# A change to a kernel

A Trainium2 kernel in Tile. Each change is traced through the code before it is run; then its result is given, and at the end why.

## The inputs

From the reference program:

~~~python
D_MODEL = 2048
BATCH = 1
SEQ = 512
DEPTH = 2
N_META = 16
CHUNK = 128
SUB = 16
EPS = 1e-6
RET_HEADS = 8
RET_DK = 128
RET_DV = 256
RET_QK = RET_HEADS * RET_DK
RET_W = RET_HEADS * RET_DV
ROPE_BASE = 10000.0
S5_W = 1024
S5_GH = 16
S5_G = S5_W // S5_GH
S5_P = 64
DT_MIN = 1e-3
DT_MAX = 1e-1
GLA_HEADS = 4
GLA_DK = 256
GLA_DV = 512
GLA_QK = GLA_HEADS * GLA_DK
GLA_W = GLA_HEADS * GLA_DV
GLA_RANK = 16
GLA_TAU = 16.0
IN_AB = 2 * RET_QK + 2 * RET_W + 2 * S5_W
OUT_AB = RET_W + S5_W
IN_C = 2 * GLA_QK + 2 * GLA_W + GLA_RANK
N_EVEN = (DEPTH + 1) // 2
N_ODD = DEPTH // 2
kernel_name = "hybrid_retention_s5_gla_meta"
_drawn_inputs = setup_inputs
def setup_inputs(seed: int = 0) -> dict:
    key = jax.random.key(seed)
    ks = jax.random.split(key, 24)
    f32 = jnp.float32
    def nrm(k, shape, scale):
        return jax.random.normal(k, shape, f32) * scale
    return {
        "x": nrm(ks[0], (BATCH, SEQ, D_MODEL), 1.0),
        "meta": nrm(ks[1], (N_META, D_MODEL), 1.0),
        "norm_ab_w": 1.0 + nrm(ks[2], (N_EVEN, D_MODEL), 0.02),
        "w_in_ab": nrm(ks[3], (N_EVEN, D_MODEL, IN_AB), D_MODEL ** -0.5),
        "ret_norm_w": 1.0 + nrm(ks[4], (N_EVEN, RET_W), 0.02),
        "s5_lam_re": -0.5 + nrm(ks[5], (N_EVEN, S5_G, S5_P), 0.01),
        "s5_lam_im": math.pi * jnp.arange(S5_P, dtype=f32) + nrm(ks[6], (N_EVEN, S5_G, S5_P), 0.01),
        "s5_log_dt": jax.random.uniform(ks[7], (N_EVEN, S5_G), f32, math.log(DT_MIN), math.log(DT_MAX)),
        "s5_b_re": nrm(ks[8], (N_EVEN, S5_G, S5_P, S5_GH), (2 * S5_GH) ** -0.5),
        "s5_b_im": nrm(ks[9], (N_EVEN, S5_G, S5_P, S5_GH), (2 * S5_GH) ** -0.5),
        "s5_c_re": nrm(ks[10], (N_EVEN, S5_G, S5_GH, S5_P), S5_P ** -0.5),
        "s5_c_im": nrm(ks[11], (N_EVEN, S5_G, S5_GH, S5_P), S5_P ** -0.5),
        "s5_d": nrm(ks[12], (N_EVEN, S5_W), 1.0),
        "s5_w_glu": nrm(ks[13], (N_EVEN, S5_W, S5_W), S5_W ** -0.5),
        "w_out_ab": nrm(ks[14], (N_EVEN, OUT_AB, D_MODEL), OUT_AB ** -0.5),
        "norm_c_w": 1.0 + nrm(ks[15], (N_ODD, D_MODEL), 0.02),
        "w_in_c": nrm(ks[16], (N_ODD, D_MODEL, IN_C), D_MODEL ** -0.5),
        "gla_w_gate": nrm(ks[17], (N_ODD, GLA_RANK, GLA_QK), GLA_RANK ** -0.5),
        "gla_b_gate": nrm(ks[18], (N_ODD, GLA_QK), 0.1),
        "gla_norm_w": 1.0 + nrm(ks[19], (N_ODD, GLA_W), 0.02),
        "w_out_c": nrm(ks[20], (N_ODD, GLA_W, D_MODEL), GLA_W ** -0.5),
        "final_norm_w": 1.0 + nrm(ks[21], (D_MODEL,), 0.02),
    }
def setup_inputs(seed=0):
    import zlib
    import numpy as np
    out = dict(_drawn_inputs(seed))
    spreads = {}
    factors = {'ret_norm_w': 5.05,
     's5_lam_re': 64.0,
     's5_lam_im': 38.4,
     's5_log_dt': 38.736,
     's5_b_re': 54.208,
     's5_b_im': 53.624,
     's5_c_re': 54.256,
     's5_c_im': 54.384,
     'norm_c_w': 2.833,
     'gla_b_gate': 2.754,
     'gla_norm_w': 18.443,
     'final_norm_w': 7.649}
    for name, (base, spread) in spreads.items():
        noise = np.random.default_rng([zlib.crc32(name.encode()), seed]).standard_normal(out[name].shape)
        drawn = base * np.exp(spread * noise) if base else spread * noise
        out[name] = __import__('jax').numpy.asarray(drawn.astype(out[name].dtype))
    for name, factor in factors.items():
        out[name] = (out[name] * factor).astype(out[name].dtype)
    return out
~~~

## The kernel

This version passes the check below. Parts that the changes do not touch are left out, as marked.

~~~python
import math
from contextlib import ExitStack
import numpy as np
import concourse.bass as bass
import concourse.tile as tile
from concourse import mybir
from concourse._compat import with_exitstack
F32 = mybir.dt.float32
F32R = mybir.dt.float32r
I32 = mybir.dt.int32
AF = mybir.ActivationFunctionType
ALU = mybir.AluOpType
AX = mybir.AxisListType
PSUM = bass.MemoryType.PSUM
DRAM = bass.MemoryType.DRAM
P = 128
D = 2048
KT = D // P
META = 16
SEQ = 512
L = META + SEQ
HALF = L // 2
NCH = SEQ // P
EPS = 1e-6
RH, RDK, RDV = 8, 128, 256
GH, GDK, GDV = 4, 256, 512
NG, GC, NP = 64, 16, 64
T = 8
NC8 = L // T
NPAIR = NG // 2
C_Q, C_K, C_V, C_ZA, C_U, C_ZB = 0, 1024, 2048, 4096, 6144, 7168
D_Q, D_K, D_V, D_Z, D_G = 0, 1024, 2048, 4096, 6144
GR = 16
MAGIC = 12582912.0
# ... lines 35 to 48 left out
    kdec = np.exp(lg[None, :] * (P - 1.0 - i[:, None])) * sc
# ... lines 50 to 66 left out
def tile_hybrid(ctx: ExitStack, tc: tile.TileContext, d: dict, out: bass.AP, dbg=None):
    nc = tc.nc
    V, A, PE, G = nc.vector, nc.scalar, nc.tensor, nc.gpsimd
# ... lines 70 to 72 left out
    cpool = es(tc.tile_pool(name="cpool", bufs=1, side="left"))
    wpool = es(tc.tile_pool(name="wpool", bufs=3, side="left"))
    xpool = es(tc.tile_pool(name="xpool", bufs=1, side="left"))
    dpool = es(tc.tile_pool(name="dpool", bufs=1, space=DRAM))
    psm = es(tc.tile_pool(name="psm", bufs=2, space=PSUM))
    psx = es(tc.tile_pool(name="psx", bufs=4, space=PSUM))
    def mx(name):
        return psx.tile([P, 512], F32, name=name, tag="mx")
    def tap(key, src, row0=None, n=None):
        if dbg is not None and key in dbg:
            dst = dbg[key]
            dma(dst if row0 is None else dst[row0:row0 + n], src)
    cst = cpool.tile([P, P + GC], F32, name="cst")
    ident = cst[:, :P]
    hmask = cst[:, P:P + GC]
    NV = 64
    voff = {}
    wv0 = cpool.tile([P, KT], F32, name="wv0")
    wv = cpool.tile([P, NV], F32, name="wv")
    def vec(nm, k):
        if nm == "norm_ab_w":
            return wv0[:, k:k + 1]
        return wv[:, voff[nm] + k:voff[nm] + k + 1]
    rb = cpool.tile([P, L], F32, name="rb")
    zcol = cpool.tile([P, 1], F32, name="zcol")
    V.memset(zcol, 0.0)
    def rsqrt(pool, ms, shape, np_, tag):
        v = pool.tile(shape, F32, name="rs_v", tag=tag + "v")
        V.tensor_scalar(v[:np_], ms, EPS, None, op0=ALU.add)
        y = pool.tile(shape, F32, name="rs_y", tag=tag + "y", bufs=2)
        V.tensor_scalar(y.bitcast(I32)[:np_], v.bitcast(I32)[:np_], -0.5, 1597463007.0, op0=ALU.mult, op1=ALU.add)
        for _ in range(3):
            t = pool.tile(shape, F32, name="rs_t", tag=tag + "t")
            V.scalar_tensor_tensor(t[:np_], y[:np_], -0.5, y[:np_], op0=ALU.mult, op1=ALU.mult)
            V.tensor_tensor(t[:np_], t[:np_], v[:np_], op=ALU.mult)
            y2 = pool.tile(shape, F32, name="rs_y", tag=tag + "y", bufs=2)
# ... lines 109 to 111 left out
    WPRI = 3000
    def panel_steps(res, wsrc, row0, col, xs, tok0=0, x0=None):
        nk = len(xs)
        x0 = tok0 if x0 is None else x0
        at = psm.tile([P, 2, 512], F32, name="acc", tag="mm")
# ... lines 117 to 122 left out
        CK = 4
        def load(kc):
            with tc.high_priority(offset=WPRI):
                wr = wpool.tile([P, CK, P], F32, name="wr")
                r = row0 + kc * CK * P
                dma(wr, wsrc[r:r + CK * P, col:col + P].rearrange("(k p) m -> p k m", p=P))
                wh = wpool.tile([P, CK, P], F32R, name="wh")
                wl = wpool.tile([P, CK, P], F32R, name="wl")
                A.copy(wh, wr)
                V.tensor_tensor(wl, wr, wh.bitcast(F32), op=ALU.subtract)
            return wh, wl
# ... lines 134 to 143 left out
        res.append(acc)
    def panel(*a, **kw):
        res = []
        for _ in panel_steps(res, *a, **kw):
            pass
        return res[0]
    def panel_pair(a, b):
        res = [], []
        for _ in zip(panel_steps(res[0], *a), panel_steps(res[1], *b), strict=True):
            pass
        return res[0][0], res[1][0]
    def early():
        return tc.high_priority(offset=WPRI)
    def halves(ap):
        return ap.rearrange("p (a b) -> p a b", a=2)
    xhl = [(xpool.tile([P, L], F32R, name=f"xh{k}"), xpool.tile([P, L], F32R, name=f"xl{k}")) for k in range(KT)]
    xT_d = dpool.tile([KT, P, L], F32, name="xT_d")
    NB = 6
    TB = L // NB
    r0a_cm = tc.tile_pool(name="r0a", bufs=1, side="right")
    r0a = r0a_cm.__enter__()
    cst0 = r0a.tile([P, 2 * L + RH * P + 3 * RH + P], F32, name="cst0")
# ... lines 166 to 169 left out
    kinv, kdec, kdecm = (cst0[:, o0 + j * RH:o0 + (j + 1) * RH] for j in range(3))
    causal = cst0[:, o0 + 3 * RH:o0 + 3 * RH + P]
    p0_cm = tc.tile_pool(name="p0", bufs=1, side="left")
    p0 = p0_cm.__enter__()
    vrow0 = p0.tile([KT, P], F32, name="vrow0")
    A.dma_start(vrow0, d["norm_ab_w"].rearrange("o (k p) -> (o k) p", p=P))
    vrows = p0.tile([NV, P], F32, name="vrows")
# ... lines 177 to 180 left out
        src = d[nm]
# ... lines 182 to 186 left out
    xt = [p0.tile([TB, D], F32, name="xt", tag="xt", bufs=6) for t in range(NB)]
    NS = 2
    with tc.high_priority(offset=10 * WPRI):
# ... lines 190 to 202 left out
    ssq = cpool.tile([TB, NB], F32, name="ssq")
    for k in range(KT):
        for hf in range(2):
# ... lines 206 to 213 left out
            raw = p0.tile([P, HALF], F32, name="raw", tag="raw", bufs=8)
# ... lines 215 to 222 left out
    for t in range(NB):
        junk = p0.tile([TB, D], F32, name="junk", tag="junk", bufs=2)
# ... lines 225 to 231 left out
    for t in range(NB):
        rsb = p0.tile([TB, P], F32, name="rsb", tag="rsb", bufs=2)
# ... lines 234 to 238 left out
    s5p_cm = tc.tile_pool(name="s5p", bufs=1, side="left")
    s5p = s5p_cm.__enter__()
    s5a_cm = tc.tile_pool(name="s5a", bufs=1, side="left")
# ... lines 242 to 247 left out
    u_d = dpool.tile([NG * GC, T, NC8], F32, name="u_d")
    k_d = dpool.tile([8, P, 8, T * GC], F32, name="k_d")
    y_d = dpool.tile([8, P, 8, NC8], F32, name="y_d")
    ca_d = dpool.tile([8, 2, NP, 2, 4, T * GC], F32, name="ca_d")
    x_d = dpool.tile([8, 2, NP, 2, 4, NC8], F32, name="x_d")
    yg_d = dpool.tile([8, P, L], F32, name="yg_d")
    U = s5a.tile([P, NG, NC8], F32, name="U")
    St = s5a.tile([P, 2, NPAIR, NC8], F32, name="St")
    def u_out(m, acc):
        ut = r0a.tile([P, T, NC8], F32, name="ut", tag="vf", bufs=3)
# ... lines 258 to 271 left out
    sb_cm = tc.tile_pool(name="sb", bufs=1, side="right")
    sb = sb_cm.__enter__()
    af = sb.tile([P, 4, NPAIR], F32, name="af")
    pw = sb.tile([P, T + 1, 2, NPAIR], F32, name="pw")
    A2 = s5p.tile([P, 2, 2, NPAIR], F32, name="A2")
    bb = [sb.tile([P, NPAIR, GC], F32, name=f"bb{j}") for j in range(2)]
    CT = [sb.tile([P, NPAIR, GC], F32, name=f"CT{j}") for j in range(2)]
    NQ = 32
    cnt = [0]
    def sm(shape=None, dt=F32):
        cnt[0] += 1
        return sd.tile(shape or [NQ, P], dt, name="z", tag="z", bufs=12)
    sd_cm = tc.tile_pool(name="sd", bufs=1, side="right")
    sd = sd_cm.__enter__()
    lr = sd.tile([NQ, P], F32, name="lr")
    li = sd.tile([NQ, P], F32, name="li")
    ld = sd.tile([NQ, 2], F32, name="ld")
    dma(lr, d["s5_lam_re"][0].rearrange("(r g) p -> r (g p)", g=2))
    dma(li, d["s5_lam_im"][0].rearrange("(r g) p -> r (g p)", g=2))
    dma(ld, d["s5_log_dt"][0].rearrange("(r g) -> r g", g=2))
    def ts(o, i, s1, s2, op0, op1=None):
        if op1 is None:
            V.tensor_scalar(o, i, s1, None, op0=op0)
        else:
            V.tensor_scalar(o, i, s1, s2, op0=op0, op1=op1)
    def tt(o, a, b, op):
        V.tensor_tensor(o, a, b, op=op)
    def stt(o, a, s, b, op0, op1):
        V.scalar_tensor_tensor(o, a, s, b, op0=op0, op1=op1)
    def dexp(o, x, shape):
# ... lines 302 to 321 left out
    def v2(ap):
        return ap.rearrange("r (g p) -> r g p", g=2)
    mag, th = sd.tile([NQ, P], F32, name="mag"), sm()
# ... lines 325 to 327 left out
    tr = sd.tile([NQ, P], F32, name="tr")
# ... lines 329 to 336 left out
    sn, hs = sd.tile([NQ, P], F32, name="sn"), sd.tile([NQ, P], F32, name="hs")
    A.activation(sn, tr, AF.Sin)
    A.activation(hs, tr, AF.Sin, scale=0.5)
    abf = sd.tile([NQ, 4, P], F32, name="abf")
    are, aim, fre, fim = (abf[:, j, :] for j in range(4))
# ... lines 342 to 368 left out
    def cmul(dst, a, b, n):
        bb = [b[:, j:j + 1, :].to_broadcast([P, n, NPAIR]) if n > 1 else b[:, j:j + 1, :] for j in range(2)]
        for j in range(2):
            q = sd.tile([P, 4, NPAIR], F32, name="cm", tag="cm", bufs=2)[:, :n]
            tt(q, a[:, :, 1, :], bb[1 - j], ALU.mult)
            tt(dst[:, :, j, :], a[:, :, 0, :], bb[j], ALU.mult)
            tt(dst[:, :, j, :], dst[:, :, j, :], q, ALU.add if j else ALU.subtract)
# ... lines 376 to 382 left out
    bt = [sd.tile([P, NPAIR, GC], F32, name="bt", tag="tmp", bufs=3) for j in range(2)]
# ... lines 384 to 388 left out
    for j in range(2):
        q = sd.tile([P, NPAIR, GC], F32, name="bq", tag="tmp", bufs=3)
# ... lines 391 to 393 left out
    for j, nm in enumerate(("s5_c_re", "s5_c_im")):
        csrc = d[nm][0].rearrange("(m g) h p -> m (g h) p", g=8)
        for mg in range(2):
            cl = sd.tile([P, 4, 2, NP], F32, name="cl", tag="tmp", bufs=3)
# ... lines 398 to 406 left out
    s1_cm = tc.tile_pool(name="s1", bufs=1, side="right")
    s1 = s1_cm.__enter__()
    def pwv(j, ps_):
        v = pw[:, 0:T, j, ps_][:, ::-1, :]
        return v.rearrange("p n r -> p r n").unsqueeze(3).to_broadcast([P, 4, T, GC])
    PT = {}
    for b4 in range(8):
        ps_ = slice(b4 * 4, b4 * 4 + 4)
        for j in range(2):
            o = s1.tile([P, 4, T, GC], F32, name="p1", tag="big", bufs=3)
            q = s1.tile([P, 4, T, GC], F32, name="p1q", tag="tmp", bufs=1)
            bv = [bb[i][:, ps_, :].unsqueeze(2).to_broadcast([P, 4, T, GC]) for i in range(2)]
            tt(q, bv[1], pwv(1 - j, ps_), ALU.mult)
            tt(o, bv[0], pwv(j, ps_), ALU.mult)
            tt(o, o, q, ALU.add if j else ALU.subtract)
            pp = mx("pp")
            for r in range(4):
                PE.transpose(pp[:, r * P:(r + 1) * P], o[:, r].rearrange("p t h -> p (t h)"), ident)
            w = s1.tile([P, 4, P], F32, name="P1T", tag="P1T", bufs=16)
            A.copy(w, pp.rearrange("p (r q) -> p r q", r=4))
            PT[b4, j] = w
    for m in range(2, 8):
        u_out(m, panel(w_in, 0, C_U + m * P, xhl))
    sk_cm = tc.tile_pool(name="sk", bufs=1, side="right")
    sk = sk_cm.__enter__()
    zero = sk.tile([P, T * GC], F32, name="zero")
    V.memset(zero, 0.0)
    for b4 in range(8):
        dma(k_d[b4], zero.unsqueeze(1).to_broadcast([P, 8, T * GC]))
    bbD = [[sk.tile([P, 4, 2, GC], F32, name=f"bbD{i}{j}") for j in range(2)] for i in range(2)]
# ... lines 437 to 439 left out
    for b4 in range(8):
        ps_ = slice(b4 * 4, b4 * 4 + 4)
        CA = []
        for j in range(2):
            o = sk.tile([P, 4, T + 1, GC], F32, name="CA", tag="CA", bufs=3)
            q = sk.tile([P, 4, T + 1, GC], F32, name="CAq", tag="tmp", bufs=1)
# ... lines 446 to 450 left out
            if j == 0:
                tt(o, o, q, ALU.subtract)
            else:
                stt(o.rearrange("p r n h -> p (r n h)"), o.rearrange("p r n h -> p (r n h)"), -1.0,
                    q.rearrange("p r n h -> p (r n h)"), ALU.mult, ALU.subtract)
            for g in range(2):
                dma(ca_d[b4, j, :, g], o[g * NP:(g + 1) * NP, :, 1:, :].rearrange("p r n h -> p r (n h)"))
            CA.append(o)
        bd = bbD[b4 % 2]
        for j in range(2):
            for g in range(2):
                A.copy(bd[j][g * NP:(g + 1) * NP, :, g, :], bb[j][g * NP:(g + 1) * NP, ps_, :])
        pk = mx("pk")
        for r in range(4):
# ... lines 465 to 468 left out
        kt = sk.tile([P, T * GC], F32, name="kt", tag="kt", bufs=1)
        A.copy(kt, pk[:, :P])
        stt(kt[:, :GC], hmask, vec("s5_d", b4), pk[:, :GC], ALU.mult, ALU.add)
        for t in range(T):
            dma(k_d[b4, t * GC:(t + 1) * GC, :, t * GC:].rearrange("h g f -> g h f"), kt[:, :(T - t) * GC])
    for b4 in range(8):
        ps_ = slice(b4 * 4, b4 * 4 + 4)
        for j in range(2):
            po = mx("po")
            for r in range(4):
                for g in range(2):
                    PE.matmul(po[g * NP:(g + 1) * NP, r * NC8:(r + 1) * NC8], PT[b4, j][:, r, g * NP:(g + 1) * NP],
                              U[:, (b4 * 4 + r) * 2 + g, :], start=True, stop=True)
            A.copy(St[:, j, ps_, :], po[:, :4 * NC8].rearrange("p (r c) -> p r c", r=4))
    sk_cm.__exit__(None, None, None)
    s1_cm.__exit__(None, None, None)
    sb_cm.__exit__(None, None, None)
    r0b_cm = tc.tile_pool(name="r0b", bufs=1, side="right")
    r0b = r0b_cm.__enter__()
    for c in range(1, NC8 - 1):
        prev = St[:, :, :, c - 1]
        q1 = s5p.tile([P, 2, NPAIR], F32, name="sc1", tag="sc", bufs=4)
        q2 = s5p.tile([P, 2, NPAIR], F32, name="sc2", tag="sc", bufs=4)
# ... lines 492 to 495 left out
    s2_cm = tc.tile_pool(name="s2", bufs=1, side="right")
    s2 = s2_cm.__enter__()
    NP3 = 3
    def state_out(b4):
        ps_ = slice(b4 * 4, b4 * 4 + 4)
        for j in range(2):
            dmab(x_d[b4, j].rearrange("p g r c -> g p (r c)"), St[:, j, ps_, :].rearrange("p r c -> p (r c)"))
    s5_in = {}
    def s5_load(b4):
        p3 = s2.tile([P, 8, T * GC], F32, name="p3", tag="p3", bufs=NP3)
        ca = s2.tile([P, 2, 4, T * GC], F32, name="ca", tag="ca", bufs=NP3)
        dma(p3, k_d[b4])
        dma(ca, ca_d[b4].rearrange("j p g r f -> (j p) g r f"))
        s5_in[b4] = p3, ca
    def s5_out(b4):
        if b4 == 0:
            for b in range(2):
                state_out(b)
        p3, ca = s5_in.pop(b4)
        xs = s2.tile([P, 2, 4, NC8], F32, name="xs", tag="xs", bufs=NP3)
        dmab(xs, x_d[b4].rearrange("j p g r c -> (j p) g r c"))
        if b4 < 6:
            state_out(b4 + 2)
        Y = s2.tile([P, 8, NC8], F32, name="Y", tag="Y", bufs=2)
        py = [mx("py0"), mx("py1")]
        for r in range(4):
            for g in range(2):
                hs = (slice(0, 64), slice(64, P))
                for ms in hs:
                    PE.matmul(py[g][ms, r * NC8:(r + 1) * NC8], p3[:, 2 * r + g, ms],
                              U[:, (b4 * 4 + r) * 2 + g, :], start=True, stop=False)
                for ms in hs:
                    PE.matmul(py[g][ms, r * NC8 + 1:(r + 1) * NC8], ca[:, g, r, ms],
                              xs[:, g, r, :NC8 - 1], start=False, stop=True)
        for g in range(2):
            A.copy(Y.rearrange("p (r g) c -> p r g c", g=2)[:, :, g, :],
                   py[g][:, :4 * NC8].rearrange("p (r c) -> p r c", r=4))
        dmab(y_d[b4], Y)
        if b4 + NP3 < 8:
            s5_load(b4 + NP3)
    def out_proj_panel(wsrc, row0, os, m, tok0=0):
        acc = panel(wsrc, row0, m * P, os, tok0=tok0, x0=0)
        hv = halves(h[m][:, tok0:])
        with early():
            tt(hv, acc, hv, ALU.add)
    def out_proj(wsrc, row0, os, tok0=0, after=None):
        for m in range(KT):
            out_proj_panel(wsrc, row0, os, m, tok0)
            if after is not None:
                after(m)
    def split(pool, src, n, tag, bufs, scale=None):
        oh = pool.tile([P, n], F32R, name="oh", tag=tag + "h", bufs=bufs)
        ol = pool.tile([P, n], F32R, name="ol", tag=tag + "l", bufs=bufs)
        A.copy(oh, src)
        tt(ol, src, oh.bitcast(F32), ALU.subtract)
        return oh, ol
    S0, S1, S2 = (slice(j * 32, j * 32 + META) for j in range(3))
    SK = 64 + META
    def stacked(pool, name, n):
        t = pool.tile([SK, n], F32R, name=name)
        V.tensor_copy(t, zcol[:SK].to_broadcast([SK, n]))
        return t
    def stack_a(t, src, scale=None):
        for rows in (S0, S1):
            if scale is None:
                A.copy(t[rows], src)
            else:
                A.activation(t[rows], src, AF.Copy, scale=scale)
        if scale is None:
            tt(t[S2], src, t.bitcast(F32)[S0], ALU.subtract)
        else:
            stt(t[S2], src, scale, t.bitcast(F32)[S0], ALU.mult, ALU.subtract)
    def stack_b(t, src):
        for rows in (S0, S2):
            A.copy(t[rows], src)
        tt(t[S1], src, t.bitcast(F32)[S0], ALU.subtract)
    NF0, NF1 = 3, 7
    def s5_gelu():
        for m in range(8):
            yt = fpool.tile([P, T, NC8], F32, name="yt", tag="f", bufs=NF0)
            for t in range(T):
                dma(yt[:, t, :], y_d[m, t * GC:(t + 1) * GC].rearrange("h g c -> g h c"))
            yg = fpool.tile([P, L], F32, name="yg", tag="f", bufs=NF0)
            A.activation(yg.rearrange("p (c t) -> p c t", t=T), yt.rearrange("p t c -> p c t"), AF.Gelu_apprx_tanh)
            dma(yg_d[m], yg)
    def rope(col, decay=None):
        acc = panel(w_in, 0, col, xhl)
        q = r0a.tile([P, L], F32, name="q", tag="qk", bufs=4)
        sw = r0a.tile([P, L], F32, name="sw", tag="vf", bufs=3)
        with early():
            A.copy(halves(sw)[0:64], acc[64:128])
            A.copy(halves(sw)[64:128], acc[0:64])
            tt(halves(q), acc, halves(ropc), ALU.mult)
        tt(sw, sw, rops, ALU.mult)
        tt(q, q, sw, ALU.add)
        if decay is not None:
            tt(q[:, :META], q[:, :META], decay[:, :META], ALU.mult)
            qc = q[:, META:].rearrange("p (c i) -> p c i", c=NCH)
            tt(qc, qc, decay.unsqueeze(1).to_broadcast([P, NCH, P]), ALU.mult)
        return q
    def toks(c):
        return slice(META + c * P, META + (c + 1) * P)
    lg = np.log1p(-np.exp2(-5.0 - np.arange(RH)))
    def ret_panels(hd, order="kqvvzz", after=lambda n: None):
        vtm = vtm3
        res, sz, nv = {}, [], 0
        for n, what in enumerate(order):
            if what == "k":
                res[what] = rope(C_K + hd * RDK)
            elif what == "q":
                res[what] = rope(C_Q + hd * RDK, qdec[:, hd, :])
            elif what == "v":
                if nv == 0:
                    vt = r0b.tile([P, NCH, RDV], F32, name="vt", tag="vt", bufs=1)
                fs = slice(nv * P, (nv + 1) * P)
                acc = panel(w_in, 0, C_V + hd * RDV + nv * P, xhl)
                vf = r0a.tile([P, L], F32, name="vf", tag="vf", bufs=3)
                with early():
                    tt(halves(vf), acc, rbh, ALU.mult)
                pt = mx("pvt")
                for c in range(NCH):
                    PE.transpose(pt[:, c * P:(c + 1) * P], vf[:, toks(c)], ident)
                A.copy(vt[:, :, fs], pt.rearrange("p (c f) -> p c f", c=NCH))
                pm = mx("pvm")
                PE.transpose(pm[:META, :P], vf[:, :META], ident)
                stack_b(vtm[:, fs], pm[:META, :P])
                nv += 1
            else:
                acc = panel(w_in, 0, C_ZA + hd * RDV + len(sz) * P, xhl)
                z = r0b.tile([P, L], F32, name="sz", tag="sz", bufs=4)
                with early():
                    tt(halves(z), acc, rbh, ALU.mult)
                A.activation(z, z, AF.Silu)
                sz.append(z)
            after(n)
        return res["k"], res["q"], vt, vtm, sz
    def ret_mix(hd, k_, q_, vt, vtm, sz):
        kw = r0b.tile([P, NCH - 1, P], F32, name="kw", tag="kw", bufs=1)
        pt = mx("pkt")
        for c in range(NCH - 1):
            PE.transpose(pt[:, c * P:(c + 1) * P], k_[:, toks(c)], ident)
        PE.transpose(pt[:META, 3 * P:4 * P], k_[:, :META], ident)
        A.activation(kw, pt[:, :3 * P].rearrange("p (c f) -> p c f", c=3), AF.Copy, scale=kdec[:, hd:hd + 1])
        stack_a(kwm3, pt[:META, 3 * P:], kdecm[:META, hd:hd + 1])
        st = r0b.tile([P, NCH, P], F32, name="st", tag="st", bufs=2)
        stm = r0b.tile([META, META], F32, name="stm", tag="stm", bufs=1)
        pt = mx("ps")
        for c in range(NCH):
            PE.matmul(pt[:, c * P:(c + 1) * P], k_[:, toks(c)], q_[:, toks(c)], start=True, stop=True)
        stt(st, pt.rearrange("p (c i) -> p c i", c=NCH), kinv[:, hd:hd + 1],
            causal.unsqueeze(1).to_broadcast([P, NCH, P]), ALU.mult, ALU.mult)
        pt = mx("psm")
        PE.matmul(pt[:META, :META], k_[:, :META], q_[:, :META], start=True, stop=True)
        stt(stm, pt[:META, :META], kinv[:META, hd:hd + 1], causal[:META, :META], ALU.mult, ALU.mult)
        stack_a(stm3, stm)
        on = r0b.tile([P, NCH, RDV], F32, name="on", tag="on", bufs=1)
        onm = r0b.tile([META, RDV], F32, name="onm", tag="onm", bufs=1)
        sq = r0b.tile([P, NCH + 1], F32, name="sq", tag="sq", bufs=2)
        V.memset(sq[:, NCH:], 0.0)
        po = mx("pom")
        PE.matmul(po[:META, :RDV], stm3, vtm, start=True, stop=True)
        A.copy(onm, po[:META, :RDV])
        S = None
        for c in range(NCH):
            pkv = mx("pkv")
            if c == 0:
                PE.matmul(pkv[:, :RDV], kwm3, vtm, start=True, stop=True)
            else:
                PE.matmul(pkv[:, :RDV], kw[:, c - 1, :], vt[:, c - 1, :], start=True, stop=True)
            S2 = r0b.tile([P, RDV], F32, name="S", tag="S", bufs=2)
            if c == 0:
                A.copy(S2, pkv[:, :RDV])
            else:
                stt(S2, S, float(np.exp(lg[hd] * P)), pkv[:, :RDV], ALU.mult, ALU.add)
            S = S2
            po = mx("po")
            PE.matmul(po[:, :RDV], st[:, c, :], vt[:, c, :], start=True, stop=False)
            PE.matmul(po[:, :RDV], q_[:, toks(c)], S, start=False, stop=True)
            A.copy(on[:, c, :], po[:, :RDV])
        jk = r0b.tile([P, RDV], F32, name="jk", tag="jk", bufs=1)
        for c in range(NCH):
            A.activation(jk, on[:, c, :], AF.Square, accum_out=sq[:, c:c + 1])
        A.activation(jk[:META], onm, AF.Square, accum_out=sq[:META, NCH:])
        ts(sq, sq, 1.0 / RDV, None, ALU.mult)
        rs = rsqrt(r0b, sq, [P, NCH + 1], P, "rs1")
        for c in range(NCH):
            ts(on[:, c, :], on[:, c, :], rs[:, c:c + 1], None, ALU.mult)
        ts(onm, onm, rs[:META, NCH:], None, ALU.mult)
        return on, onm, sz
    def ret_fin(hd, O, on, onm, sz):
        for j in range(2):
            pt, pm = mx("pot"), mx("pom2")
            for c in range(NCH):
                PE.transpose(pt[:, c * P:(c + 1) * P], on[:, c, j * P:(j + 1) * P], ident)
            PE.transpose(pm[:, :META], onm[:, j * P:(j + 1) * P], ident[:META, :META])
            of = r0a.tile([P, L], F32, name="of", tag="vf", bufs=3)
            w_ = vec("ret_norm_w", hd * 2 + j)
            stt(of[:, META:], pt, w_, sz[j][:, META:], ALU.mult, ALU.mult)
            stt(of[:, :META], pm[:, :META], w_, sz[j][:, :META], ALU.mult, ALU.mult)
            tap("oaT", of, (hd * 2 + j) * P, P)
            O.append(split(opool, of, L, "O", 4))
    kwm3, stm3 = stacked(r0b, "kwm3", P), stacked(r0b, "stm3", META)
    vtm3 = stacked(r0b, "vtm3", RDV)
    p_0 = ret_panels(0)
    with early():
        m_0 = ret_mix(0, *p_0)
    for b4 in range(NP3):
        s5_load(b4)
    steps = {4: (0, 1, 2), 5: (3, 4, 5, 6, 7)}
    p_1 = ret_panels(1, "zkqzvv", lambda n: [s5_out(b4) for b4 in steps.get(n, ())])
    s2_cm.__exit__(None, None, None)
    s5a_cm.__exit__(None, None, None)
    s5p_cm.__exit__(None, None, None)
    if dbg is not None and "y_d" in dbg:
        dma(dbg["y_d"], y_d[:, :, :, :])
    hpool = es(tc.tile_pool(name="hpool", bufs=1, side="left"))
    h = []
    for k in range(KT):
        t = hpool.tile([P, L], F32, name=f"h{k}")
        dma(t, xT_d[k])
        h.append(t)
    opool_cm = tc.tile_pool(name="opool", bufs=1, side="left")
    opool = opool_cm.__enter__()
    fpool_cm = tc.tile_pool(name="fpool", bufs=1, side="left")
    fpool = fpool_cm.__enter__()
    O = []
    cur = p_1
    for hd in range(1, RH):
        def before(n):
            if n == 0:
                if hd == 1:
                    ret_fin(0, O, *m_0)
                before.mixed = ret_mix(hd, *cur)
            elif n == 1:
                ret_fin(hd, O, *before.mixed)
        if hd < RH - 1:
# ... lines 732 to 736 left out
        if hd % 2 == 1 and hd < RH - 1:
            out_proj(w_out, (hd - 1) * RDV, O)
            O = []
        if hd == 2:
            s5_gelu()
    pend = (w_out, (RH - 2) * RDV, O)
    fpool_cm.__exit__(None, None, None)
    r0b_cm.__exit__(None, None, None)
    r0a_cm.__exit__(None, None, None)
    r1p_cm = tc.tile_pool(name="r1p", bufs=1, side="right", reuse_waits="tile")
    r1p = r1p_cm.__enter__()
    fpool_cm = tc.tile_pool(name="fpool2", bufs=1, side="left", reuse_waits="tile")
    fpool = fpool_cm.__enter__()
    yhl = []
    for m in range(8):
        yg = fpool.tile([P, L], F32, name="yg", tag="f", bufs=NF1)
        dma(yg, yg_d[m])
        yhl.append(split(r1p, yg, L, "y", 8))
    def glu(grp):
        res = []
        for m4 in range(4):
            m = grp * 4 + m4
            acc = panel(w_in, 0, C_ZB + m * P, xhl)
            z = fpool.tile([P, L], F32, name="zb", tag="f", bufs=NF1)
            with early():
                tt(halves(z), acc, rbh, ALU.mult)
            A.activation(z, z, AF.Silu)
            res.append(z)
        for m4 in range(4):
            m = grp * 4 + m4
            z = res[m4]
            acc = panel(d["s5_w_glu"][0], 0, m * P, yhl)
            sg = fpool.tile([P, L], F32, name="sg", tag="f", bufs=NF1)
# ... lines 770 to 779 left out
    O = [split(opool, z, L, "O", 4) for z in ob]
    ob = glu(1)
    out_proj(w_out, RDV * RH, O)
    O = [split(r1p, z, L, "O", 4) for z in ob]
    sqa = hpool.tile([P, L], F32, name="sqa")
    GM = 32 + GR
    wgc = []
    wr = fpool.tile([P, L], F32, name="wr", tag="f", bufs=NF1)[:, :KT * GR].rearrange("p (k m) -> p k m", k=KT)
    dma(wr, d["w_in_c"][0, :, D_G:D_G + GR].rearrange("(k p) m -> p k m", p=P))
    for q in range(2):
        w = fpool.tile([P, L], F32, name="wgc", tag="f", bufs=NF1).bitcast(F32R)
        w = w[:, :8 * GM].rearrange("p (k m) -> p k m", k=8)
        wq = wr[:, q * 8:(q + 1) * 8, :]
        V.tensor_copy(w[:, :, GR:32], zcol.unsqueeze(2).to_broadcast([P, 8, 32 - GR]))
        A.copy(w[:, :, :GR], wq)
        tt(w[:, :, 32:], wq, w.bitcast(F32)[:, :, :GR], ALU.subtract)
        wgc.append(w)
    def finish(m):
        xh, xl = xhl[m]
        w_ = vec("norm_c_w", m)
        A.activation(xh, h[m], AF.Copy, scale=w_)
        stt(xl, h[m], w_, xh.bitcast(F32), ALU.mult, ALU.subtract)
        if m == 0:
            A.activation(sqa, h[m], AF.Square)
        else:
            s = fpool.tile([P, L], F32, name="s", tag="f", bufs=NF1)
            A.activation(s, h[m], AF.Square)
            (G if m < KT - 2 else V).tensor_tensor(sqa, sqa, s, op=ALU.add)
        tap("h1T", h[m], m * P, P)
    out_proj(w_out, 2048 + 512, O, after=finish)
    r1p_cm.__exit__(None, None, None)
    if dbg is not None and dbg.get("stop") == "l0":
        return
    w_in = d["w_in_c"][0]
    w_out = d["w_out_c"][0]
    glow = stacked(hpool, "glow", L)
    one = hpool.tile([P, 1], F32, name="one")
    V.memset(one, 1.0)
    accg = psm.tile([P, 2, 512], F32, name="accg", tag="mm")
    for k in range(KT):
        for xi, x in enumerate(xhl[k]):
            for hf in range(2):
                PE.matmul(accg[:GM, hf, :HALF], wgc[k // 8][:, k % 8, :], x[:, hf * HALF:(hf + 1) * HALF],
                          start=(k + xi == 0), stop=(k == KT - 1 and xi == 1))
    accg = accg[:, :, :HALF]
    fpool_cm.__exit__(None, None, None)
    opool_cm.__exit__(None, None, None)
    pq = mx("pq")
    sq = hpool.tile([P, NCH + 1], F32, name="sq1")
    V.memset(sq, 0.0)
    for c in range(NCH):
        PE.matmul(pq[:, c:c + 1], sqa[:, toks(c)], one, start=True, stop=True)
    PE.matmul(pq[:META, NCH:NCH + 1], sqa[:, :META], one, start=True, stop=True)
    ts(sq[:, :NCH], pq[:, :NCH], 1.0 / D, None, ALU.mult)
    ts(sq[:META, NCH:], pq[:META, NCH:NCH + 1], 1.0 / D, None, ALU.mult)
    rs = rsqrt(hpool, sq, [P, NCH + 1], P, "rs2")
    gz_cm = tc.tile_pool(name="gz", bufs=1, side="right", reuse_waits="tile")
    gz = gz_cm.__enter__()
    rsb = gz.tile([P, NCH + 1, P], F32, name="rsb")
    V.tensor_copy(rsb, rs.unsqueeze(2).to_broadcast([P, NCH + 1, P]))
    pr, prm = mx("pr"), mx("prm")
    for c in range(NCH):
        PE.matmul(pr[:, c * P:(c + 1) * P], rsb[:, c, :], ident, start=True, stop=True)
    PE.matmul(prm[:, :META], rsb[:META, NCH, :], ident[:META, :META], start=True, stop=True)
    A.copy(rb[:, META:], pr)
    A.copy(rb[:, :META], prm[:, :META])
    g_ = gz.tile([GR, L], F32, name="g_")
    A.copy(halves(g_), accg[32:32 + GR])
    tt(halves(g_), accg[:GR], halves(g_), ALU.add)
    tt(g_, g_, rb[:GR], ALU.mult)
    stack_b(glow, g_)
    gz_cm.__exit__(None, None, None)
    gp = es(tc.tile_pool(name="gp", bufs=1, side="right", reuse_waits="tile"))
    NL, NT = 7, 7
    cst1 = gp.tile([P, NL * 64 + P], F32, name="cst1")
# ... lines 855 to 857 left out
    def gt(name, tag, bufs, shape=None):
        return gp.tile(shape or [P, L], F32, name=name, tag=tag, bufs=bufs)
# ... lines 860 to 863 left out
    def last_weights(f4):
        for k in range(4):
            tag, bufs = (("q", 2), ("S", 2))[k % 2]
            wr = gt("wr", tag, bufs, [P, 512])
            r = (GH - 1) * GDV + k * P
            dma(wr, w_out[r:r + P, f4 * 512:(f4 + 1) * 512])
            wh, wl = (t[:, :512] for t in xhl[f4 * 4 + k])
            A.copy(wh, wr)
            tt(wl, wr, wh.bitcast(F32), ALU.subtract)
            w3[f4].append((wh, wl))
    def last_norm():
        for f4, (tag, bufs) in enumerate((("k", 2), ("k", 2), ("b", 2), ("b", 2))):
            wb.append(gt("wb", tag, bufs))
            dma(wb[f4][:, :512], d["final_norm_w"][f4 * 512:(f4 + 1) * 512].unsqueeze(0).to_broadcast([P, 512]))
    def turn_group(f4):
        pts = []
        for c in range(NCH):
            pt = mx("pf")
            for f in range(4):
                PE.transpose(pt[:, f * P:(f + 1) * P], h[f4 * 4 + f][:, toks(c)], ident)
            pts.append(pt)
        for c in range(NCH):
            if c % 2:
                V.tensor_copy(h[f4 * 4 + c][:, :512], pts[c])
            else:
                A.copy(h[f4 * 4 + c][:, :512], pts[c])
    def evac(parts, src):
        if len(parts) == 1:
            A.copy(parts[0], src)
        else:
            A.copy(parts[0].bitcast(F32R), src)
            tt(parts[1].bitcast(F32R), src, parts[0], ALU.subtract)
    def products(o, pairs):
        todo = []
        for a, b in pairs:
            if len(a) == 1:
                todo.append((a[0], b[0]))
            else:
                (ah, al), (bh, bl) = ([t.bitcast(F32R) for t in x] for x in (a, b))
                todo += [(ah, bh), (ah, bl), (al, bh)]
        for n, (a, b) in enumerate(todo):
            PE.matmul(o, a, b, start=(n == 0), stop=(n == len(todo) - 1))
    def gate(hd, on, zs):
        O = []
        for j in range(4):
            pt = mx("pot")
            for c in range(NCH):
                PE.transpose(pt[:, c * P:(c + 1) * P], on[c][:, j * P:(j + 1) * P], ident)
            of = gt("of", "tmp", NT, [P, SEQ])
            stt(of, pt, vec("gla_norm_w", hd * 4 + j), zs[j], ALU.mult, ALU.mult)
            tap("ogT", of, (hd * 4 + j) * P, P)
            if hd < GH - 1:
                if j == 0:
                    ohl = [gt("o_", tag, 1, [P, NCH, GDV]) for tag in ("Oh", "Ol")]
                oh, ol = (t[:, j, :].bitcast(F32R) for t in ohl)
            else:
                if j == 0:
                    o4 = gt("o4", "vt", 1, [P, NCH, GDV])
                tag, bufs = (("S", 2), ("q", 2))[j // 2]
                oh, ol = o4[:, j, :].bitcast(F32R), gt("o_", tag, bufs, [P, SEQ]).bitcast(F32R)
            A.copy(oh, of)
            tt(ol, of, oh.bitcast(F32), ALU.subtract)
            O.append((oh, ol))
        return O
    def gate_weights(hd):
        wr = gt("wr", "tmp", NT)[:GR, :GDK]
        dma(wr, d["gla_w_gate"][0, :, hd * GDK:(hd + 1) * GDK])
        stack_a(wg, wr)
    done = None
    gate_weights(0)
    for hd in range(GH):
        bs = []
        for j in range(2):
# ... lines 937 to 940 left out
            for hf in range(2):
                sl = slice(hf * HALF, (hf + 1) * HALF)
                PE.matmul(px[hf][:, :HALF], wg[:, j * P:(j + 1) * P], glow[:, sl], start=True, stop=True)
                A.activation(e[:, sl], px[hf][:, :HALF], AF.Abs, bias=vec("gla_b_gate", f))
                ts(la[:, sl], px[hf][:, :HALF], vec("gla_b_gate", f), 0.0, ALU.add, ALU.min)
            A.activation(e, e, AF.Exp, scale=-1.0)
            A.activation(e, e, AF.Ln, bias=1.0)
            tt(la, la, e, ALU.subtract)
            b = gt("b", "b", 2)
            for lo, hi in [(0, META)] + [(META + c * P, META + (c + 1) * P) for c in range(NCH)]:
                V.tensor_tensor_scan(b[:, lo:hi], one.to_broadcast([P, hi - lo]), la[:, lo:hi], 0.0,
                                     op0=ALU.mult, op1=ALU.add)
            bs.append((b, la))
        if hd < GH - 1:
            gate_weights(hd + 1)
        ks, qs = [], []
        odd = []
        for j in range(2):
            acc = panel(w_in, 0, D_K + hd * GDK + j * P, xhl)
            k_ = gt("k", "k", 2)
            with early():
                tt(halves(k_), acc, rbh, ALU.mult)
            ks.append(k_)
        for j in range(2):
            acc = panel(w_in, 0, D_Q + hd * GDK + j * P, xhl, tok0=META)
            q_ = gt("q", "q", 2, [P, SEQ])
            with early():
                stt(halves(q_), acc, 1.0 / 16, rbm, ALU.mult, ALU.mult)
            qs.append(q_)
        if done is not None:
            O = gate(*done)
        st = gt("st", "st", 1, [P, SEQ])
        G.memset(st, 0.0)
        pd, p1 = mx("pd"), mx("p1")
        for j in range(2):
            b, la = bs[j]
            qo = gt("qo", "qh", 2, [P, SEQ])[:, :SEQ // 2]
            ev = lambda ap: ap[:, META:].rearrange("p (n two) -> p n two", two=2)[:, :, 1]
            A.activation(qo, ev(la), AF.Exp, scale=1.0 / 16)
            tt(qo, qo, qs[j].rearrange("p (n two) -> p n two", two=2)[:, :, 1], ALU.mult)
            odd.append(qo)
        for c in range(NCH):
            for j in range(2):
                PE.matmul(pd[:, c * P:(c + 1) * P], ks[j][:, toks(c)], qs[j][:, c * P:(c + 1) * P],
                          start=(j == 0), stop=(j == 1))
        for c in range(NCH):
            for j in range(2):
                for r in (0, 64):
                    PE.matmul(p1[r:r + 64, c * 64:(c + 1) * 64], ks[j][:, META + c * P + r:META + c * P + r + 64],
                              odd[j][:, c * 64:(c + 1) * 64], start=(j == 0), stop=(j == 1))
        stv = st.rearrange("p (c i) -> p c i", c=NCH)
        V.copy_predicated(stv, dmask.unsqueeze(1).to_broadcast([P, NCH, P]), pd.rearrange("p (c i) -> p c i", c=NCH))
        def place(sz, lv, ps):
            nb = 64 // sz
            n = 64 if sz == 64 else P
            o = st[:n].rearrange("p (c b two s) -> p c b two s", c=NCH, two=2, s=sz)[:, :, :, 1, :]
            m_ = lmask[lv][:n].rearrange("p (b s) -> p b s", s=sz).unsqueeze(1).to_broadcast([n, NCH, nb, sz])
            V.copy_predicated(o, m_, ps[:n, :NCH * 64].rearrange("p (c b s) -> p c b s", c=NCH, s=sz))
        place(1, NL - 1, p1)
        for lv, sz in enumerate((64, 32, 16, 8, 4, 2)):
            NBk = SEQ // (2 * sz)
            kh, qh = [], []
            for j in range(2):
                b = bs[j][0][:, META:].rearrange("p (n two s) -> p n two s", two=2, s=sz)
                ref = b[:, :, 0, sz - 1].unsqueeze(2).to_broadcast([P, NBk, sz])
                e = gt("E", "tmp", NT, [P, SEQ])
                ev_ = e.rearrange("p (n two s) -> p n two s", two=2, s=sz)
                tt(ev_[:, :, 0, :], ref, b[:, :, 0, :], ALU.subtract)
                tt(ev_[:, :, 1, :], b[:, :, 1, :], ref, ALU.subtract)
                A.activation(e, e, AF.Exp, scale=1.0 / 16)
                q_ = gt("qh", "qh", 2, [P, SEQ])[:, :SEQ // 2]
                tt(q_.rearrange("p (n s) -> p n s", s=sz), ev_[:, :, 1, :],
                   qs[j].rearrange("p (n two s) -> p n two s", two=2, s=sz)[:, :, 1, :], ALU.mult)
# ... lines 1014 to 1023 left out
        parts = 2 if hd < GH - 1 else 1
        kwt = [gt("kwt", f"kwt{i}", 1, [P, NCH - 1, GDK]) for i in range(parts)]
        decs = []
        NK = META + (NCH - 1) * P
# ... lines 1028 to 1050 left out
        vt = [gt("vt", tag, 1, [P, NCH, GDV]) for tag in (("Oh", "Ol") if parts == 2 else ("vt",))]
# ... lines 1052 to 1081 left out
        S = []
# ... lines 1083 to 1091 left out
        on = []
# ... lines 1093 to 1153 left out
_INS = ["x", "meta", "norm_ab_w", "w_in_ab", "ret_norm_w", "s5_lam_re", "s5_lam_im", "s5_log_dt",
        "s5_b_re", "s5_b_im", "s5_c_re", "s5_c_im", "s5_d", "s5_w_glu", "w_out_ab",
        "norm_c_w", "w_in_c", "gla_w_gate", "gla_b_gate", "gla_norm_w", "w_out_c", "final_norm_w"]
def kernel(**inputs):
# ... lines 1158 to 1163 left out
    for name, a in data.items():
        arrays[f"in_{name}_dram"] = a
        args[name] = nc.dram_tensor(f"in_{name}_dram", a.shape, mybir.dt.from_np(a.dtype), kind="ExternalInput").ap()
    out = nc.dram_tensor("out_dram", (1, SEQ, D), F32, kind="ExternalOutput").ap()
# ... lines 1168 to 1172 left out
~~~

## The check

Each version is built for the chip and then run in the instruction-level simulator with its race detector on. The run must end, and the outputs must be finite and agree with the reference within bounds. A version can fail by a data race, a semaphore race, a deadlock, NaN or inf, wrong values, a read of memory that it has not written, or a refusal by the build. The simulator fills memory that was never written with NaN and refuses most reads of bytes that still belong to an earlier tile. Tile gives a tile its slot at its first write; tiles of one tag take their slots in the order in which the code first writes them, while other ready work may be reordered; a deadlock over slots is found when the kernel is built.

## Change 1, to the kernel above

~~~diff
--- before.py
+++ after.py
@@ -516,7 +516,7 @@
         dmab(xs, x_d[b4].rearrange("j p g r c -> (j p) g r c"))
         if b4 < 6:
             state_out(b4 + 2)
-        Y = s2.tile([P, 8, NC8], F32, name="Y", tag="Y", bufs=2)
+        Y = s2.tile([P, 8, NC8], F32, name="Y", tag="Y", bufs=1)
         py = [mx("py0"), mx("py1")]
         for r in range(4):
             for g in range(2):
@@ -569,7 +569,27 @@
         for rows in (S0, S2):
             A.copy(t[rows], src)
         tt(t[S1], src, t.bitcast(F32)[S0], ALU.subtract)
-    NF0, NF1 = 3, 7
+    def evac(parts, src, scale=None):
+        hi = parts[0].bitcast(F32R) if len(parts) == 2 else parts[0]
+        if scale is None:
+            A.copy(hi, src)
+        else:
+            A.activation(hi, src, AF.Copy, scale=scale)
+        if len(parts) == 2 and scale is None:
+            tt(parts[1].bitcast(F32R), src, parts[0], ALU.subtract)
+        elif len(parts) == 2:
+            stt(parts[1].bitcast(F32R), src, scale, parts[0], ALU.mult, ALU.subtract)
+    def products(o, pairs):
+        todo = []
+        for a, b in pairs:
+            if len(a) == 1:
+                todo.append((a[0], b[0]))
+            else:
+                (ah, al), (bh, bl) = ([t.bitcast(F32R) for t in x] for x in (a, b))
+                todo += [(ah, bh), (ah, bl), (al, bh)]
+        for n, (a, b) in enumerate(todo):
+            PE.matmul(o, a, b, start=(n == 0), stop=(n == len(todo) - 1))
+    NF0, NF1 = 1, 7
     def s5_gelu():
         for m in range(8):
             yt = fpool.tile([P, T, NC8], F32, name="yt", tag="f", bufs=NF0)
@@ -606,7 +626,7 @@
                 res[what] = rope(C_Q + hd * RDK, qdec[:, hd, :])
             elif what == "v":
                 if nv == 0:
-                    vt = r0b.tile([P, NCH, RDV], F32, name="vt", tag="vt", bufs=1)
+                    vt = [r0b.tile([P, NCH, RDV], F32, name="vt", tag=f"vt{i}", bufs=1) for i in range(2 if hd else 1)]
                 fs = slice(nv * P, (nv + 1) * P)
                 acc = panel(w_in, 0, C_V + hd * RDV + nv * P, xhl)
                 vf = r0a.tile([P, L], F32, name="vf", tag="vf", bufs=3)
@@ -615,7 +635,7 @@
                 pt = mx("pvt")
                 for c in range(NCH):
                     PE.transpose(pt[:, c * P:(c + 1) * P], vf[:, toks(c)], ident)
-                A.copy(vt[:, :, fs], pt.rearrange("p (c f) -> p c f", c=NCH))
+                evac([t[:, :, fs] for t in vt], pt.rearrange("p (c f) -> p c f", c=NCH))
                 pm = mx("pvm")
                 PE.transpose(pm[:META, :P], vf[:, :META], ident)
                 stack_b(vtm[:, fs], pm[:META, :P])
@@ -630,20 +650,29 @@
             after(n)
         return res["k"], res["q"], vt, vtm, sz
     def ret_mix(hd, k_, q_, vt, vtm, sz):
-        kw = r0b.tile([P, NCH - 1, P], F32, name="kw", tag="kw", bufs=1)
+        kw = [r0b.tile([P, NCH - 1, P], F32, name="kw", tag="kw", bufs=1)]
+        if hd:
+            kw.append(r0c.tile([P, NCH - 1, P], F32, name="kw", tag="kw", bufs=1))
         pt = mx("pkt")
         for c in range(NCH - 1):
             PE.transpose(pt[:, c * P:(c + 1) * P], k_[:, toks(c)], ident)
         PE.transpose(pt[:META, 3 * P:4 * P], k_[:, :META], ident)
-        A.activation(kw, pt[:, :3 * P].rearrange("p (c f) -> p c f", c=3), AF.Copy, scale=kdec[:, hd:hd + 1])
+        evac(kw, pt[:, :3 * P].rearrange("p (c f) -> p c f", c=3), kdec[:, hd:hd + 1])
         stack_a(kwm3, pt[:META, 3 * P:], kdecm[:META, hd:hd + 1])
-        st = r0b.tile([P, NCH, P], F32, name="st", tag="st", bufs=2)
+        st = r0b.tile([P, NCH, P], F32, name="st", tag="st", bufs=1)
+        sts, qs = [st], [q_[:, META:]]
+        if hd:
+            sts = [r0c.tile([P, NCH, P], F32, name="st_", tag=f"st{i}", bufs=1) for i in range(2)]
+            qs = [r0c.tile([P, SEQ], F32, name="q_", tag=f"q{i}", bufs=1) for i in range(2)]
+            evac(qs, q_[:, META:])
         stm = r0b.tile([META, META], F32, name="stm", tag="stm", bufs=1)
         pt = mx("ps")
         for c in range(NCH):
             PE.matmul(pt[:, c * P:(c + 1) * P], k_[:, toks(c)], q_[:, toks(c)], start=True, stop=True)
         stt(st, pt.rearrange("p (c i) -> p c i", c=NCH), kinv[:, hd:hd + 1],
             causal.unsqueeze(1).to_broadcast([P, NCH, P]), ALU.mult, ALU.mult)
+        if hd:
+            evac(sts, st)
         pt = mx("psm")
         PE.matmul(pt[:META, :META], k_[:, :META], q_[:, :META], start=True, stop=True)
         stt(stm, pt[:META, :META], kinv[:META, hd:hd + 1], causal[:META, :META], ALU.mult, ALU.mult)
@@ -661,16 +690,20 @@
             if c == 0:
                 PE.matmul(pkv[:, :RDV], kwm3, vtm, start=True, stop=True)
             else:
-                PE.matmul(pkv[:, :RDV], kw[:, c - 1, :], vt[:, c - 1, :], start=True, stop=True)
+                products(pkv[:, :RDV], [([t[:, c - 1, :] for t in kw], [t[:, c - 1, :] for t in vt])])
             S2 = r0b.tile([P, RDV], F32, name="S", tag="S", bufs=2)
             if c == 0:
                 A.copy(S2, pkv[:, :RDV])
             else:
                 stt(S2, S, float(np.exp(lg[hd] * P)), pkv[:, :RDV], ALU.mult, ALU.add)
             S = S2
+            Ss = [S]
+            if hd:
+                Ss = [r0c.tile([P, RDV], F32, name="S_", tag=f"S{i}", bufs=1) for i in range(2)]
+                evac(Ss, S)
             po = mx("po")
-            PE.matmul(po[:, :RDV], st[:, c, :], vt[:, c, :], start=True, stop=False)
-            PE.matmul(po[:, :RDV], q_[:, toks(c)], S, start=False, stop=True)
+            products(po[:, :RDV], [([t[:, c, :] for t in sts], [t[:, c, :] for t in vt]),
+                                   ([t[:, c * P:(c + 1) * P] for t in qs], Ss)])
             A.copy(on[:, c, :], po[:, :RDV])
         jk = r0b.tile([P, RDV], F32, name="jk", tag="jk", bufs=1)
         for c in range(NCH):
@@ -704,6 +737,8 @@
     steps = {4: (0, 1, 2), 5: (3, 4, 5, 6, 7)}
     p_1 = ret_panels(1, "zkqzvv", lambda n: [s5_out(b4) for b4 in steps.get(n, ())])
     s2_cm.__exit__(None, None, None)
+    r0c_cm = tc.tile_pool(name="r0c", bufs=1, side="right", reuse_waits="tile")
+    r0c = r0c_cm.__enter__()
     s5a_cm.__exit__(None, None, None)
     s5p_cm.__exit__(None, None, None)
     if dbg is not None and "y_d" in dbg:
@@ -741,6 +776,7 @@
             s5_gelu()
     pend = (w_out, (RH - 2) * RDV, O)
     fpool_cm.__exit__(None, None, None)
+    r0c_cm.__exit__(None, None, None)
     r0b_cm.__exit__(None, None, None)
     r0a_cm.__exit__(None, None, None)
     r1p_cm = tc.tile_pool(name="r1p", bufs=1, side="right", reuse_waits="tile")
@@ -887,22 +923,6 @@
                 V.tensor_copy(h[f4 * 4 + c][:, :512], pts[c])
             else:
                 A.copy(h[f4 * 4 + c][:, :512], pts[c])
-    def evac(parts, src):
-        if len(parts) == 1:
-            A.copy(parts[0], src)
-        else:
-            A.copy(parts[0].bitcast(F32R), src)
-            tt(parts[1].bitcast(F32R), src, parts[0], ALU.subtract)
-    def products(o, pairs):
-        todo = []
-        for a, b in pairs:
-            if len(a) == 1:
-                todo.append((a[0], b[0]))
-            else:
-                (ah, al), (bh, bl) = ([t.bitcast(F32R) for t in x] for x in (a, b))
-                todo += [(ah, bh), (ah, bl), (al, bh)]
-        for n, (a, b) in enumerate(todo):
-            PE.matmul(o, a, b, start=(n == 0), stop=(n == len(todo) - 1))
     def gate(hd, on, zs):
         O = []
         for j in range(4):
~~~

### Trace

1. Hunks in order.
 - Hunk 1: `Y` in `s2`, tag "Y", `bufs` 2 to 1; one slot of 8·66·4 = 2112 B goes.
 - Hunk 2: `evac` and `products` are defined earlier, `evac` with a `scale`; `NF0` goes 3 to 1, which sets `bufs` of tag "f" in the first `fpool`.
 - Hunks 3, 4: `vt` becomes a list on tags `vt0`, `vt1` in `r0b` (one part for head 0); `evac` fills it.
 - Hunk 5: `kw` becomes a list; `st` `bufs` 2 to 1; new `sts`, `qs` in `r0c` (tags `st0`, `st1`, `q0`, `q1`).
 - Hunk 6: `pkv` and `po` products go through `products`; new `Ss` on tags `S0`, `S1`.
 - Hunks 7, 8: pool `r0c` opens on the right after `s2` closes and exits before `r0b`.
 - Hunk 9: the old `evac` and `products` are removed.

2. `Y` with one slot. Trip b4=0: `A.copy(Y...)` twice, then `dmab(y_d[b4], Y)`. Trip b4=1: the first `A.copy` into the new `Y` waits for the release of Y(0), whose last accessor is that DMA. The DMA depends only on the copies of trip 0. Trips 3 and 7 have the same shape. The wait is always on an earlier trip, so this costs time only.

3. `evac` and `products` as moved. The later GLA callers pass `evac(parts, src)` with no scale: one part copies plainly, two parts split into a rounded high half and `src - high`. Both arithmetic paths equal the removed ones. With a scale, `A.activation(hi, src, AF.Copy, scale=scale)` and `stt(parts[1].bitcast(F32R), src, scale, parts[0], ALU.mult, ALU.subtract)` give `src*scale - hi`. Only one PSUM tensor input enters each VectorE instruction, as the Trainium skill's PSUM page requires, since `parts[0]` is in SBUF and the pointer scalar is not a tensor input. The names are bound before `ret_mix(0, ...)` runs. This closes.

4. Are bytes of the new lists written before they are read? For head 1, `evac([t[:, :, fs] for t in vt], ...)` fills columns 0:128 and then 128:256 of both parts. `kw` high and low are filled over 3·128 columns, and `products` reads index `c - 1` = 0, 1, 2. `evac(qs, q_[:, META:])` covers 512 columns, and reads use `c * P:(c + 1) * P` for c = 0..3, which is the span `toks(c)` named before. `evac(sts, st)` covers all four c. `evac(Ss, S)` precedes each `products(po...)`. Every read has a writer under its own name.

5. Is the PSUM group kept? For head 1, `todo` for `po` holds six matmuls, start on n=0 and stop on n=5, all F32R on both operands. For head 0 it holds two plain F32 matmuls with the old flags. The `pkv` group has three or one. The target columns are `:RDV` of one `mx` tile, and each group owns its tile. The dropped low·low term is small, and the same scheme already serves the GLA layer.

6. Does head 0 touch `r0c` before it exists? `ret_mix(0, *p_0)` runs before `r0c` opens, but every `r0c.tile` in `ret_mix` stands under `if hd:`. Head 1 and later mix inside `before`, after `r0c = r0c_cm.__enter__()`. On the right side the stack is r0a, r0b, r0c, and the exits run r0c, r0b, r0a. No name or nesting fault.

7. Slots in the new tags. `S0` and `S1` with one slot each: trip c=1 writes wait for the `po` matmuls of c=0, which depend on nothing later. `st` with one slot: its readers are `evac(sts, st)` (or the head 0 matmuls), all earlier than the next head's write. `vt0` takes head 1 after head 0's mix has read it, and the mix is written before `p_1`. These waits point backward. The `ret_panels` calls of heads 2 to 7 lie in lines left out, so nothing is claimed about them beyond the unchanged one-slot count for `vt`.

8. Space while head 1 onward mixes, per partition in bytes, small tiles rounded to 32.
 - Left: cpool 576+64+256+2112+32+32 = 3072; wpool 3·3·2048 = 18432; xpool 32·2112 = 67584; hpool 16·2112 + 2·2112 + 192 = 38208; opool 8·2112 = 16896; fpool 1·2112. Sum 146304.
 - Right: r0a 8928 + 4·2112 + 3·2112 = 23712. r0b: vt 8192, sz 8448, kw 1536, st 2048, stm 64, on 4096, onm 1024, sq 64, S 2048, jk 1024, rsqrt 128, kwm3 512, stm3 64, vtm3 1024 = 30272. r0c: 1536 + 2·2048 + 2·2048 + 2·1024 = 11776. Sum 65760.
 - Total 212064. The SBUF page of the Trainium skill gives 224 − 16, about 208 KiB usable, so about 800 B remain on the printed tiles. Left-out lines could add tiles, so this is a narrow fit rather than a proof. One more `fpool` slot would give 214176, over the limit; this fits with the cut of `NF0` to 1.
 - While `s2` is open, `r0b` grows by 4096 − 2048 and `s2` shrinks by 2112, a net −64.

9. Can `s5_gelu` live on one "f" slot? The lines, untouched by the diff, are: `yt = fpool.tile([P, T, NC8], ..., tag="f", bufs=NF0)`, eight `dma(yt[:, t, :], ...)`, then `yg = fpool.tile([P, L], ..., tag="f", bufs=NF0)` and `A.activation(yg.rearrange(...), yt.rearrange(...), AF.Gelu_apprx_tanh)`, then `dma(yg_d[m], yg)`.
 - m=0: the first DMA into `yt` takes the only slot of tag "f".
 - The first write of `yg` is the activation, so that instruction must obtain a slot of tag "f".
 - The only slot belongs to `yt`. Its release depends on all accessors of `yt`, and the last accessor is this same activation, which reads `yt`.
 - The activation therefore waits for a release that waits for the activation.

10. Does any line free the slot earlier or separate the two tiles? Both tiles name `tag="f"` in the same pool; they are two `tile()` calls, not one tile updated in place. `bufs=NF0` is 1 on both. Reordering cannot help: nothing else produces `yg`, and `yt` must be written before the activation. With the former `NF0 = 3`, `yt` and `yg` held separate slots with one to spare, so this cycle could not form. The call site `if hd == 2: s5_gelu()` is reached, since `for hd in range(1, RH)` includes 2, and the `fpool` there is the one opened as "fpool". `NF1 = 7` serves only the second pool.

11. Weighing. The new arithmetic, operands, writers and flags close, and the space sum fits on the printed lines with a small margin; a refusal for space is possible only through unseen tiles. The self-wait at the gelu activation is certain on every schedule, at m=0, and is found when slots are assigned at the build. The forecast is a deadlock over the single "f" slot shared by `yt` and `yg`.

Verdict before the run: it deadlocks (chance of passing: 3 in 100).

### Result

The version deadlocked.

~~~text
DeadlockException: Deadlock detected!
Tile yg_7326 (needed by I-7327, InstActivation from kernel.py::599) is waiting for a slot of tag 'f' of pool 'fpool' (bufs=1); all of that tag's slots are held by yt_7317.
Tile acc_12705 (needed by I-12712, InstMatmult from kernel.py::141) is waiting for a slot of tag 'mm' of pool 'psm' (bufs=2); all of that tag's slots are held by acc_12457, acc_12581.
Tile wh_12798 (needed by I-12800, InstTensorCopy from kernel.py::131) is waiting for a slot of tag 'wh' (without tag= or offset=, a tile's tag is its name) of pool 'wpool' (bufs=3); all of that tag's slots are held by wh_12708, wh_12738, wh_12768.
Tile wr_12890 (needed by I-12891, InstDMACopy from kernel.py::128) is waiting for a slot of tag 'wr' (without tag= or offset=, a tile's tag is its name) of pool 'wpool' (bufs=3); all of that tag's slots are held by wr_12796, wr_12830, wr_12860.
If the tiles on a line above must be live at the same time, raise bufs= for their tag or give some of them another tag.
  line 1188, in kernel: with tile.TileContext(nc) as tc:
~~~

## Trying a fix

Step 9 of the trace found this fault. The message's first line names it: `yg_7326`, needed by the `InstActivation` I-7327, waits for a slot of tag 'f' in `fpool` (bufs=1), held by `yt_7317`, which that activation reads. `NF0` at 1 set it off; `yg` needs a second home.

~~~diff
--- before.py
+++ after.py
@@ -596,5 +596,5 @@
             for t in range(T):
                 dma(yt[:, t, :], y_d[m, t * GC:(t + 1) * GC].rearrange("h g c -> g h c"))
-            yg = fpool.tile([P, L], F32, name="yg", tag="f", bufs=NF0)
+            yg = r0a.tile([P, L], F32, name="yg", tag="vf", bufs=3)
             A.activation(yg.rearrange("p (c t) -> p c t", t=T), yt.rearrange("p t c -> p c t"), AF.Gelu_apprx_tanh)
             dma(yg_d[m], yg)
~~~

`yt` keeps the single "f" slot and `yg` takes one of the three existing "vf" slots in `r0a`, so the activation no longer waits on itself. Both tiles need 2112 B, so the total stays at 212064, where `NF0 = 2` would reach 214176. Each "vf" tile is consumed by work written before later ones need its slot, and `yg` is freed by its store. Left-out tiles or a fault in `r0c` remain the risk. Chance of passing: 86 in 100.

The patched version passed the check.

The run confirms that `yt` on the single "f" slot and `yg` on "vf" build and pass; the patched version was not run on a chip. The patch cures the fault for the check and keeps `NF0 = 1` and the new arithmetic. It gives up some room in "vf": `yg` now shares three slots with `q`'s partner `sw`, and with `vf`, `of` and `ut`. That each "vf" tile is used up before its slot is needed again rests in part on left-out lines, 258 to 271 in `u_out` and 732 to 736 in the head loop, so for those only the pass speaks. The run tested the hunks together and proves none alone.

## Why change 1 failed

Two rules decide the case: Tile gives a tile its slot at its first write, as the check states, and a tile's release depends on all its accessors. In the passing kernel `NF0 = 3` gave the source and the result of the gelu activation separate slots.

`r0a` can hold the result because it is still open: its exit stands after the loop that calls `s5_gelu`.

On a chip. The build stops while the instructions are being ordered, so no program exists and nothing reaches a chip.

The trace in hindsight. The forecast was right. Steps 9 and 10 decided it, and both hold.

On the printed tiles, step 8 recounts to 146304 + 65760 = 212064, leaving about 800 B of about 208 KiB.

Step 7 left heads 2 to 7 open because their `ret_panels` calls are in left-out lines, and step 8 rested on printed tiles only. The patched version keeps `Y` and `st` with one slot, `r0c` and an unchanged pool total, since "vf" already had three slots. Its pass shows that the space, the operands and those waits hold together in the check.

To carry over. When a change lowers `bufs` for a tag, look in that pool for two tiles of the tag that must be live together: the first write of one reads the other, or a later use of the other depends on that write. Such a pair needs two slots of the tag, or one of its tiles must take another tag.
